# A change to a kernel

A Trainium2 kernel in raw Bass. Each change is traced through the code before it is run; then its result is given, and at the end why.

## The inputs

From the reference program:

~~~python
D_MODEL = 1024
BATCH = 1
SEQ = 256
DEPTH = 1
CHUNK = 64
Q_BLOCK = 128
N_MEM = 256
EPS = 1e-6
HG_HEADS = 4
HG_DK = 128
HG_DV = 128
HG_WIDTH = HG_HEADS * HG_DK
FOX_HEADS = 8
FOX_DH = 64
FOX_WIDTH = FOX_HEADS * FOX_DH
MEM_HEADS = 4
MEM_DH = 128
MEM_WIDTH = MEM_HEADS * MEM_DH
N_BRANCH = 3
D_FF = 2816
CONV_W = 3
IN_SPLITS = (HG_WIDTH, HG_WIDTH, HG_WIDTH, HG_WIDTH,
             FOX_WIDTH, FOX_WIDTH, FOX_WIDTH, FOX_HEADS,
             MEM_WIDTH, N_BRANCH * D_MODEL)
IN_COLS = 4 * HG_WIDTH + 3 * FOX_WIDTH + FOX_HEADS + MEM_WIDTH + N_BRANCH * D_MODEL
HEAD_DIM = 64
N_DIFF_HEADS = (D_MODEL // 2) // (2 * HEAD_DIM)
N_DIL_HEADS = (D_MODEL // 2) // HEAD_DIM
DIFF_WIDTH = N_DIFF_HEADS * 2 * HEAD_DIM
DIL_WIDTH = N_DIL_HEADS * HEAD_DIM
MIX_WIDTH = DIFF_WIDTH + DIL_WIDTH
D_FF_2 = 256 * ((8 * D_MODEL // 3 + 255) // 256)
DILATED_CONFIGS = ((128, 1), (512, 4), (2048, 16))
NUM_BUCKETS = 32
MAX_DISTANCE = 2048
_drawn_inputs = setup_inputs
def setup_inputs(seed=0):
    out = dict(first_inputs(seed))
    for name, value in second_inputs(seed + 1).items():
        if name != "x":
            out[name + "_2"] = value
    return out
def setup_inputs(seed=0):
    import zlib
    import numpy as np
    out = dict(_drawn_inputs(seed))
    spreads = {}
    factors = {'norm_mix_g': 3.459,
     'norm_mem_g': 8.0,
     'hgrn_lb_logits': 8.0,
     'hgrn_norm_g': 6.749,
     'fox_f_bias': 3.678,
     'fox_q_norm_g': 8.0,
     'fox_k_norm_g': 8.0,
     'mem_q_norm_g': 8.0,
     'mem_k_norm_g': 8.0,
     'norm_ffn_g': 11.135,
     'ffn_conv_b': 15.35,
     'ffn1_norm_2': 10.194,
     'lambda_q1_2': 200.0,
     'lambda_k2_2': 200.0,
     'ffn2_norm_2': 30.248,
     'mix_norm_2': 8.0,
     'lambda_k1_2': 64.0,
     'lambda_q2_2': 3.655,
     'subln_gain_2': 64.0,
     'rel_bias_2': 24.784}
    for name, (base, spread) in spreads.items():
        noise = np.random.default_rng([zlib.crc32(name.encode()), seed]).standard_normal(out[name].shape)
        drawn = base * np.exp(spread * noise) if base else spread * noise
        out[name] = __import__('jax').numpy.asarray(drawn.astype(out[name].dtype))
    for name, factor in factors.items():
        out[name] = (out[name] * factor).astype(out[name].dtype)
    return out
~~~

## The kernel

This version passes the check below. Parts that the changes do not touch are left out, as marked.

~~~python
import concourse.bass as bass
from concourse import mybir
from concourse.alu_op_type import AluOpType as ALU
from contextlib import ExitStack
F32 = mybir.dt.float32
F32R = mybir.dt.float32r
U8 = mybir.dt.uint8
I32 = mybir.dt.int32
ACT = mybir.ActivationFunctionType
AXX = mybir.AxisListType.X
EPS = 1e-6
ROOT = 1024 ** -0.5
BIG = 1e30
FF = 2816
HALVES = (1, 2, 4, 8, 16, 32, 64)
LEVELS = [[(b, 32, a, 32 - a) for b in range(0, 128, 32)] for a in HALVES[:5]] + [
    [(b, 32, 32, 32) for b in (0, 64)], [(0, 64, 64, 64)]]
C_ID, C_TRI, C_CM, C_FS = 0, 128, 256, 512
# ... lines 19 to 21 left out
EIGHT = tuple(range(8))
# ... lines 23 to 30 left out
        self.banks, self.n = banks, 0
    def take(self):
        self.n += 1
        return self.banks[(self.n - 1) % len(self.banks)]
class Tiles:
    def __init__(self):
        self.at, self.full, self.free = {}, [0] * 8, [0] * 8
    def take(self, key, b, full=True):
        before = self.free[b]
        self.full[b] += full
        self.free[b] += 1
        self.at[key] = (b, self.full[b], self.free[b])
        return before
class Count:
    def __init__(self, sem):
        self.sem, self.n = sem, 0
    def next(self):
        self.n += 1
        return self.sem, 1
    def now(self):
        return self.sem, self.n
def ffn_plan(f, wa, a0, wv, v0, wd):
    seq = []
    for j in range(12):
# ... lines 55 to 57 left out
        seq += [(("down", f, d), block(wd, 256 * d, 256, 0, 1024)) for d in downs]
    return seq
def cols(w, a, n=256):
    return w[0][:, a:a + n]
def block(w, r, nr, a, n):
# ... lines 63 to 75 stand in the diff
    plan += [(("mq", u), cols(w_in, 3592 + 256 * u)) for u in range(2)]
    branches = [[(("br", bi, u), block(I[name], 0, 512, 512 * u, 512)) for u in range(2)]
# ... lines 78 to 84 stand in the diff
    plan += ffn_plan(1, I["ffn1_w_gate_2"], 0, I["ffn1_w_up_2"], 0, I["ffn1_w_down_2"])
    for name, u, a in (("qa", 0, 0), ("ka", 0, 512), ("va", 0, 1024), ("qa", 1, 0), ("ka", 1, 512), ("va", 1, 1024),
                       ("qb", 0, 1536), ("kb", 0, 2048), ("qb", 1, 1536), ("kb", 1, 2048), ("vb", 0, 2560), ("vb", 1, 2560)):
        plan += [((name, u), cols(w_in2, a + 256 * u))]
    plan += wide_units(4, I["w_out_2"])
    plan += ffn_plan(2, I["ffn2_w_gate_2"], 0, I["ffn2_w_up_2"], 0, I["ffn2_w_down_2"])
    return plan
def v3(x):
    return x.rearrange("p (t n) -> p t n", t=2)
def heads(x, n):
    return x.rearrange("p (h d) -> p h d", h=n)
def build(nc, plan, I, out):
    ctx = ExitStack()
    with ctx:
        def sb(name, n, dt=F32, parts=128):
            return ctx.enter_context(nc.sbuf_tensor(name, [parts, n], dt))
        def sem(name):
            return ctx.enter_context(nc.semaphore(name))
# ... lines 103 to 111 left out
        BIGT = sb("BIGT", 6144)
        HG = sb("HG", 5 * 1024)
        Am, Ax = sb("Am", 1024), sb("Ax", 512)
        Iv, Sg, Vt, Vm = sb("Iv", 1024), sb("Sg", 1024), sb("Vt", 1024), sb("Vm", 1024)
        P = [sb(f"P{i}", 512) for i in range(2)]
# ... lines 117 to 120 left out
        F2 = sb("F2", 256)
        GT, masks, VT = sb("GT", 112), sb("masks", 6 * 32, U8), sb("VT", NROWS)
        ps = ctx.enter_context(nc.psum_tensor("ps", [128, 4096], F32))
        bank = [ps[:, 512 * i:512 * i + 512] for i in range(8)]
# ... lines 125 to 129 left out
        raw_in = [sem(f"raw_in{i}") for i in range(NR)]
        first_in = [sem(f"first_in{p}") for p in range(5)]
        w1_in = [sem(f"w1_in{p}") for p in range(2)]
        x_in, c_in, gt_in, vt_in, fb_in, lam_in, masks_in, mem_in, mt_in, gain_in, bias_in, out_st = (
            sem(n) for n in ("x_in", "c_in", "gt_in", "vt_in", "fb_in", "lam_in", "masks_in", "mem_in", "mt_in", "gain_in",
                             "bias_in", "out_st"))
        xt_hi, xt_lo, mt_hi, mt_lo = (sem(n) for n in ("xt_hi", "xt_lo", "mt_hi", "mt_lo"))
        w0_hi, w0_lo, w1_hi, w1_lo = (sem(n) for n in ("w0_hi", "w0_lo", "w1_hi", "w1_lo"))
# ... lines 138 to 143 stand in the diff
        f_sig, q_sig, q_made, g_sig, g_made = (sem(n) for n in ("f_sig", "q_sig", "q_made", "g_sig", "g_made"))
        am_clear, near_placed = sem("am_clear"), sem("near_placed")
        lb_sub, lb_exp, steps_set = sem("lb_sub"), sem("lb_exp"), sem("steps_set")
        lam_mul, lam_sum, lam_exp, lam_made = (sem(n) for n in ("lam_mul", "lam_sum", "lam_exp", "lam_made"))
        f_made, k_made, f_ln = (sem(n) for n in ("f_made", "k_made", "f_ln"))
        dec_sub, dec_exp, dec_mul = (sem(n) for n in ("dec_sub", "dec_exp", "dec_mul"))
        ch_sub, ch_exp, ch_mul = (sem(n) for n in ("ch_sub", "ch_exp", "ch_mul"))
        ho_sq, ho_sum, ho_rs, ya_made = (sem(n) for n in ("ho_sq", "ho_sum", "ho_rs", "ya_made"))
        lg_neg, lg_abs, lg_exp, lg_one, lg_ln, lf_made = (
            sem(n) for n in ("lg_neg", "lg_abs", "lg_exp", "lg_one", "lg_ln", "lf_made"))
        fk_made, fq_made = (sem(n) for n in ("fk_made", "fq_made"))
        lf_clear = sem("lf_clear")
        mem_sq, mem_rs, gate_sig = (sem(n) for n in ("mem_sq", "mem_rs", "gate_sig"))
        h_sq, h_sum, h_made = (sem(n) for n in ("h_sq", "h_sum", "h_made"))
        guard, pv_done, comb_made, share_made = sem("guard"), sem("pv_done"), sem("comb_made"), sem("share_made")
        bias_neg, bias_made = sem("bias_neg"), sem("bias_made")
        oa_sq, oa_sum, oa_done, sub_made = (sem(n) for n in ("oa_sq", "oa_sum", "oa_done", "sub_made"))
        mrg_fox, mrg_all, m_hi, m_lo = (sem(n) for n in ("mrg_fox", "mrg_all", "m_hi", "m_lo"))
# ... lines 162 to 165 left out
        ident = C[:, C_ID:C_ID + 128]
# ... lines 167 to 171 left out
        Q, K, G, E0, E1 = (HG[:, 1024 * j:1024 * j + 1024] for j in range(5))
# ... lines 173 to 177 left out
        first = BIGT[:, 0:4096].rearrange("p (k s n) -> p k s n", s=2, n=256)
# ... lines 179 to 204 left out
            return BIGT[:, n * 256:n * 256 + 256]
        U = {key: i for i, (key, _) in enumerate(plan)}
        NU = len(plan)
# ... lines 208 to 214 stand in the diff
        def free(key):
            return ps_free[at[key][0]], at[key][2]
        def emptied(key):
            return ps_free[at[key][0]], 1
# ... lines 219 to 222 left out
        def hT_at(k):
# ... lines 224 to 241 left out
        def yT_at(k):
# ... lines 243 to 255 left out
        def gain_col(g, k):
            return GT[:, 8 * g + k:8 * g + k + 1]
# ... lines 258 to 267 left out
        def pe_program(pe):
            W, T = Banks(0, 1), Banks(2, 3, 4, 5)
            WF, UP = Banks(0, 1, 6, 7), Banks(0, 6)
            def take(key, b, filled=True):
                before = tiles.take(key, b, filled)
                if before:
                    pe.wait_ge(ps_free[b], before)
                return bank[b]
            def weights(i):
                pe.wait_ge(w_lo, i + 1)
            def three(o, lw, rw, ks, first, last, ready=None):
# ... lines 279 to 295 stand in the diff
            def weight_left(i, n, o):
                s = i % NS
                return (lambda k: wh[s][:, k * n + o:k * n + o + 128], lambda k: wl[s][:, k * n + o:k * n + o + 128])
# ... lines 299 to 301 left out
            def weight_wide(i, r):
                s = i % NS
                return (lambda k: wh[s][:, (k - 4 * r) * 512:(k - 4 * r) * 512 + 512],
                        lambda k: wl[s][:, (k - 4 * r) * 512:(k - 4 * r) * 512 + 512])
            def left(src, m):
                return (lambda k: src(k)[0][:, m * 128:m * 128 + 128], lambda k: src(k)[1][:, m * 128:m * 128 + 128])
            def right(src):
                return (lambda k: src(k)[0], lambda k: src(k)[1])
            def rows_out(key, banks, mid=None):
# ... lines 311 to 313 left out
                for m in range(2):
                    ins = three(t[:, m * 256:m * 256 + 256], weight_left(i, 256, m * 128), right(hT_at),
                                EIGHT, True, True)
                    if m == 0 and mid:
                        mid()
                ins.then_inc(ps_full[b], 1)
                unit_end[i] = full(key)
# ... lines 321 to 334 stand in the diff
                weights(i)
                for m in range(2):
                    ins = three(t[:, m * 256:m * 256 + 256], left(src, m), weight_right(i, 256), EIGHT, True, True,
                                ready if m == 0 else None)
                    if m == 0 and mid:
# ... lines 340 to 345 stand in the diff
                if split:
                    turn_no[key] = len(turn_no) + 1
                for q in range(4):
                    k, m = 2 * p + q // 2, q % 2
                    ins = pe.transpose(t[:, q * 128:q * 128 + 128], src[:, m * n + k * 128:m * n + k * 128 + 128], ident)
# ... lines 351 to 357 stand in the diff
                pe.wait_ge(diag_made, 2 * k + 2)
                if k == 0:
                    pe.wait_ge(ones_set, 1)
                for m in range(2):
                    ins = pe.matmul(t[:, m * 128:m * 128 + 128], ones[:, :], diag[:, m * 128:m * 128 + 128], start=True,
                                    stop=True)
                ins.then_inc(ps_full[b], 1)
            def norm_pair(key0, key1, k):
                keys = (key0, key1)
                bs = [[WF.take(), WF.take()] for _ in range(2)]
                for half, ks in enumerate(((4, 5, 6, 7), (0, 1, 2, 3))):
                    for j in range(2):
                        i = U[keys[j]]
                        for m in range(2):
                            b = bs[j][m]
                            t = bank[b] if half else take(keys[j] + (m,), b)
# ... lines 374 to 380 stand in the diff
                                norm_turn(k, 0)
                                norm_turn(k, 1)
                        if half:
# ... lines 384 to 408 stand in the diff
            i_ff, b_ff = U["ff"], T.take()
            t_ff = take("ff", b_ff)
            i, bs = U["hf", 0], [WF.take(), WF.take()]
            ts = [take(("hf", 0, m), bs[m]) for m in range(2)]
            weights(i_ff)
            for n, ks in enumerate(PIECES):
# ... lines 415 to 417 left out
                if n == 4:
                    ins.then_inc(ps_full[b_ff], 1)
                pe.wait_ge(*((w0_lo, n + 1) if n < 4 else (w_lo, i + 1)))
                for m in range(2):
                    ins = three(ts[m][:, 0:256], weight_left(i, 256, m * 128), right(hT_at), ks, n == 0, n == 4)
                    if n == 4:
                        ins.then_inc(ps_full[bs[m]], 1)
# ... lines 425 to 427 left out
            for m in range(2):
                for n, ks in enumerate((EIGHT[0:4], EIGHT[4:8])):
                    if m == 0:
                        pe.wait_ge(*((w_lo, i + 1) if n else (w1_lo, 1)))
                    ins = three(t[:, m * 256:m * 256 + 256], weight_left(i, 256, m * 128), right(hT_at), ks, n == 0, n == 1)
            ins.then_inc(ps_full[b], 1)
# ... lines 434 to 449 stand in the diff
                pe.wait_ge(q_made, 2)
                t = take("kq", b)
# ... lines 452 to 455 left out
                ins.then_inc(ps_full[b], 1)
            def level_products(n):
# ... lines 458 to 465 left out
                ins.then_inc(ps_full[b], 1)
# ... lines 467 to 528 left out
            def pair_scores(i):
                bs = [T.take(), T.take()]
                ts = [take(("s", 1, i + j), bs[j]) for j in range(2)]
# ... lines 532 to 587 left out
                            ins.then_inc(pv_done, 1)
            def mem_values(i):
                h = i - 8
# ... lines 591 to 597 stand in the diff
                                    Vm[:, kb * 512 + h * 128:kb * 512 + h * 128 + 128],
                                    turned(0, i)[:, kb * 256:kb * 256 + 256], start=kb == 0, stop=kb == 1)
                ins.then_inc(pv_done, 1)
            def step(a, s=None, t=None, vs=()):
                if s is not None:
                    pair_scores(s) if a else scores(a, s)
                for v in vs:
                    if a == 0 and v >= 8:
                        mem_values(v)
                    elif a == 1 and v < 8:
                        values(a, v)
                    elif v % 2 == 0:
                        pair_values(a, v)
                if t is not None:
                    turns(a, t)
            def head_turn(name, u, src):
                pe.wait_ge(h_made, HEADS.index((name, u)) + 1)
                turn(("ht", name, u), src, u, 512, False)
            def branch(bi, u, half, src, ready=None):
                i, b = U["br", bi, u], W.take()
                t = take(("br", bi, u, half), b)
                if half == 0:
                    weights(i)
                for m in range(2):
                    o = (2 * half + m) * 128
                    ins = three(t[:, m * 256:m * 256 + 256], weight_left(i, 512, o), right(src), EIGHT[:4], True, True,
                                ready if m == 0 else None)
                ins.then_inc(ps_full[b], 1)
                unit_end[i] = full(("br", bi, u, half))
            def hT_c(k):
# ... lines 628 to 640 left out
            def other_fox_heads():
                step(0, None, 2, [0, 1])
                head_turn("fq", 1, E0)
                head_turn("fk", 1, E1)
            toks_out(("mq", 0), W, mid=other_fox_heads)
# ... lines 646 to 670 stand in the diff
            branch(1, 1, 0, hT_at)
            step(0, None, None, [11])
# ... lines 673 to 679 stand in the diff
            def stretch(key, t, m, ks):
                ins = three(t[:, :], left(yhT_at, m), weight_wide(U[key], key[3]), ks, ks[0] == 0, ks[-1] == 7)
                if ks[-1] == 7:
                    ins.then_inc(ps_full[at["out", key[1], key[2], m][0]], 1)
                if m == 1 and ks[-1] == 7:
                    unit_end[U[key]] = full(("out", key[1], key[2], 1))
                elif m == 1 and ks[-1] == 3:
                    ins.then_inc(half_done, 1)
                    half_count[0] += 1
                    unit_end[U[key]] = (half_done, half_count[0])
            def second_half(k):
                ts = begin_half(k, 0)
# ... lines 692 to 699 left out
            ts = begin_half(1, 1)
# ... lines 701 to 719 left out
                             j == 10 or (f, j, n) == (2, 9, 1))
            def down_begin(f, j):
                weights(U["down", f, j])
# ... lines 723 to 733 stand in the diff
                            ins = down_part(f, j - 1, n)
                        ins.then_inc(down_done, 1)
                        unit_end[U["down", f, j - 1]] = (down_done, 10 * f + j)
                if k_next is None:
# ... lines 738 to 745 left out
                for n in (2, 3, 0, 1):
                    down_part(f, 10, n).then_inc(ps_full[acc[n]], 1)
# ... lines 748 to 799 left out
            ts = begin_half(4, 1, W)
# ... lines 801 to 815 left out
        def act_program(act):
            seq = Count(a_seq)
            hi_next = [0]
            def hi_to(i):
                while hi_next[0] <= min(i, NU - 1):
# ... lines 821 to 823 left out
                    if j >= NS:
                        act.wait_ge(*unit_end[j - NS])
                    act.wait_ge(*raw_ready(j))
                    act.activation(wh[j % NS][:, 0:n], raw[j % NR][:, 0:n], ACT.Copy).then_inc(w_hi, 1)
            def begin(key, ahead=2):
                hi_to(U[key] + ahead)
            def turn_hi_part(key, hi, p, scale=1.0):
                act.wait_ge(*full(key))
                act.activation(hi[:, p * 512:p * 512 + 512], bank[at[key][0]][:, :], ACT.Copy,
                               scale=scale).then_inc(turn_hi, 1)
            def values_hi(key, done, hi, p):
                act.wait_ge(pv_done, done)
                act.activation(hi[:, p * 512:p * 512 + 512], bank[at[key][0]][:, :], ACT.Copy).then_inc(turn_hi, 1)
            def turn_hi_gained(key, p, g):
                act.wait_ge(*full(key))
                for j in range(2):
                    c = p * 512 + j * 256
                    act.activation(hTh[:, c:c + 256], bank[at[key][0]][:, j * 256:j * 256 + 256], ACT.Copy,
                                   scale=gain_col(g, 2 * p + j)).then_inc(*((turn_hi, 1) if j else seq.next()))
            def squares(k, half, ready=()):
                for m in range(2):
                    if ready:
                        act.wait_ge(*ready[m])
                    before = 4 * k + 2 * (1 - half) + m - 2
                    if before >= 0:
                        act.wait_ge(sq_made, before + 1)
                    act.activation(E0[:, m * 512:m * 512 + 512], X[:, m * 1024 + half * 512:m * 1024 + half * 512 + 512],
                                   ACT.Square, scale=ROOT, accum_out=stat[k][0][:, 2 * half + m:2 * half + m + 1]).then_inc(sq_made, 1)
            def toks_scaled(dst, key, rs, n=256):
                act.wait_ge(*full(key))
# ... lines 854 to 859 stand in the diff
            def norm_turns(k, hold):
                act.wait_ge(*x_ready(k, 0))
                act.wait_ge(*x_ready(k, 1))
                squares(k, 0)
                act.wait_ge(*unit_end[hold])
                for p in (0, 1):
                    turn_hi_gained(("n", k, p), p, k)
            rs0, mrs = stat[0][1], mstat[1]
            act.dma_start(GT[:, :], I["gains"]).then_inc(gt_in, 16)
            act.wait_ge(ones_set, 1)
            act.activation(lams, ones[:, 0:2], ACT.Copy).then_inc(*seq.next())
            act.wait_ge(gt_in, 16)
            for n, ks in enumerate(PIECES):
                act.wait_ge(first_in[n], 16)
                gained_hi(ks, 0, x_first, xt_hi)
                if n == 0:
                    act.activation(wh[0][:, 0:64], GT[:, 48:112], ACT.Copy).then_inc(w_hi, 1)
                act.activation(first_wide(wh[1], ks), first[:, ks[0]:ks[-1] + 1, 1, :],
                               ACT.Copy).then_inc(*((w0_hi, 1) if n < 4 else (w_hi, 1)))
            for p in range(2):
                c = slice(p * 1024, p * 1024 + 1024)
                act.wait_ge(w1_in[p], 16)
                act.activation(wh[2][:, c], raw[2][:, c], ACT.Copy).then_inc(*((w_hi, 1) if p else (w1_hi, 1)))
# ... lines 883 to 888 left out
            for u in range(2):
                s = E0[:, u * 512:u * 512 + 512]
                act.wait_ge(*free(("hf", 0, 1) if u == 0 else ("hf", 1)))
                act.activation(s, s, ACT.Sigmoid).then_inc(f_sig, 1)
            for u in range(2):
# ... lines 894 to 914 stand in the diff
            act.wait_ge(lg_one, 1)
            act.activation(ffa, ffa, ACT.Ln).then_inc(lg_ln, 1)
# ... lines 917 to 923 stand in the diff
                act.activation(E[n % 2], E[n % 2], ACT.Exp).then_inc(dec_exp, 1)
            def gate_sigmoid(j):
                g = BIGT[:, j * 1024:j * 1024 + 1024]
                act.wait_ge(*free(("gate", 2 * j + 1)))
                act.activation(g, g, ACT.Sigmoid).then_inc(gate_sig, 1)
            def mem_squares(half):
                act.wait_ge(mem_in, 16)
                for m in range(2):
                    if half or m:
                        act.wait_ge(mem_sq, 2 * half + m)
                    act.activation(Vm[:, 0:512], Hn[:, m * 1024 + half * 512:m * 1024 + half * 512 + 512], ACT.Square,
                                   accum_out=mstat[0][:, 2 * half + m:2 * half + m + 1]).then_inc(mem_sq, 1)
# ... lines 936 to 1018 left out
            act.wait_ge(*unit_end[U["mq", 1]])
# ... lines 1020 to 1024 left out
            begin(("mk", 0))
            act.wait_ge(mem_rs, 1)
            act.wait_ge(*full(("ht", "fk", 1)))
            head_norm("mk", 0, mrs, E1, sq_a)
# ... lines 1029 to 1039 stand in the diff
                values_hi(("fo", p), values_at(0, 4 * p + 3), hTh, p)
            exps(0, 10)
            exps(0, 11)
# ... lines 1043 to 1046 left out
            def merged_hi(p):
                h = (hTh if p > 1 else yTh)[:, p % 2 * 512:p % 2 * 512 + 512]
                act.wait_ge(mrg_all, p + 1)
                act.wait_ge(*unit_end[U["br", 1, 1] if p > 1 else U["br", 0, 1]])
                act.activation(h, merged[:, p * 512:p * 512 + 512], ACT.Copy).then_inc(m_hi, 1)
# ... lines 1052 to 1081 left out
            def ffn(f, k, yT_free, k_next):
                for j in range(11):
                    n = 11 * f + j
                    keys = (("up", f, j, 0), ("up", f, j, 1))
# ... lines 1086 to 1100 left out
                    if f == 0:
                        for m in range(2):
                            act.activation(c[:, m * 256:m * 256 + 256], g[:, m * 256:m * 256 + 256], ACT.Identity,
                                           scale=col("cw", 44 + 2 * j + m), bias=col("cb", 2 * j + m)).then_inc(cv_in, 1)
# ... lines 1105 to 1213 left out
        def dve_program(dve):
            seq = Count(v_seq)
            lo_next = [0]
            def lo_to(i):
                while lo_next[0] <= min(i, NU - 1):
                    j = lo_next[0]
                    lo_next[0] += 1
                    n = width(j)
                    dve.wait_ge(w_hi, j + 1)
                    dve.tensor_tensor(wl[j % NS][:, 0:n], raw[j % NR][:, 0:n], wh[j % NS][:, 0:n].bitcast(F32),
                                      ALU.subtract).then_inc(w_lo, 1)
            def lo_half(j, part):
                c = slice(part * 1024, part * 1024 + 1024)
                if part == 0:
                    dve.wait_ge(w_hi, j + 1)
                else:
                    lo_next[0] = j + 1
                dve.tensor_tensor(wl[j % NS][:, c], raw[j % NR][:, c], wh[j % NS][:, c].bitcast(F32),
                                  ALU.subtract).then_inc(*((w_lo, 1) if part else seq.next()))
            def begin(key, ahead=2):
                lo_to(U[key] + ahead)
            def turn_lo_part(key, hi, lo, p, scale=None):
                h, l, t = hi[:, p * 512:p * 512 + 512], lo[:, p * 512:p * 512 + 512], bank[at[key][0]]
                dve.wait_ge(turn_hi, turn_no[key])
                if scale is None:
                    ins = dve.tensor_tensor(l, t[:, :], h.bitcast(F32), ALU.subtract)
                else:
                    ins = dve.scalar_tensor_tensor(out=l, in0=t[:, :], scalar=scale, in1=h.bitcast(F32),
                                                   op0=ALU.mult, op1=ALU.subtract)
                ins.then_inc(*emptied(key))
            def turn_lo_gained(key, p, g):
                dve.wait_ge(turn_hi, turn_no[key])
                for j in range(2):
# ... lines 1247 to 1253 stand in the diff
                dve.wait_ge(*seq.now())
                dve.tensor_scalar(y.bitcast(I32), a.bitcast(I32), -0.5, MAGIC, ALU.mult, ALU.add).then_inc(*seq.next())
                for r in range(3):
                    dve.wait_ge(*seq.now())
                    dve.scalar_tensor_tensor(out=t, in0=y, scalar=-0.5, in1=y, op0=ALU.mult,
                                             op1=ALU.mult).then_inc(*seq.next())
                    dve.wait_ge(*seq.now())
                    dve.tensor_tensor(t, t, a, ALU.mult).then_inc(*seq.next())
                    dve.wait_ge(*seq.now())
                    dve.scalar_tensor_tensor(out=y, in0=t, scalar=1.5, in1=y, op0=ALU.add,
                                             op1=ALU.mult).then_inc(*(seq.next() if r < 2 else (rstd_made, 1)))
            def norm_end(k):
# ... lines 1266 to 1268 left out
                dve.wait_ge(rstd_made, k + 1)
# ... lines 1270 to 1320 left out
            for p in range(2):
                c = slice(p * 1024, p * 1024 + 1024)
                dve.wait_ge(*((w_hi, 3) if p else (w1_hi, 1)))
                dve.tensor_tensor(wl[2][:, c], raw[2][:, c], wh[2][:, c].bitcast(F32),
                                  ALU.subtract).then_inc(*((w_lo, 1) if p else (w1_lo, 1)))
            lo_next[0] = 3
            dve.wait_ge(*full("ff"))
            dve.tensor_copy(F2[0:8, 0:256], bank[at["ff"][0]][0:8, 0:256]).then_inc(*emptied("ff"))
# ... lines 1329 to 1335 left out
            for u in range(2):
                begin(("hq", u))
                s = Q[:, u * 512:u * 512 + 512]
# ... lines 1339 to 1349 stand in the diff
            dve.wait_ge(*seq.now())
            dve.tensor_tensor(lbe[:, 0:4], L0, lbm, ALU.subtract).then_inc(lb_sub, 1)
            dve.tensor_tensor(lbe[:, 4:8], L1, lbm, ALU.subtract).then_inc(lb_sub, 1)
            dve.wait_ge(lb_exp, 1)
            dve.tensor_tensor(lbm, lbe[:, 0:4], lbe[:, 4:8], ALU.add).then_inc(*seq.next())
            dve.wait_ge(*seq.now())
            dve.reciprocal(lbm, lbm).then_inc(*seq.next())
            dve.wait_ge(*seq.now())
            dve.tensor_tensor(lb, lbe[:, 0:4], lbm, ALU.mult).then_inc(*seq.next())
            dve.wait_ge(*seq.now())
# ... lines 1360 to 1362 left out
            dve.wait_ge(*seq.now())
# ... lines 1364 to 1375 left out
            def level_sub(n):
                half = HALVES[n]
# ... lines 1378 to 1391 left out
            def near_out(key, n, a):
                mk = masks[:, n * 32 + a:n * 32 + 32].unsqueeze(1).to_broadcast([128, 8, 32 - a])
# ... lines 1394 to 1417 left out
            def chunk_sub():
                g4, e4 = (x.rearrange("p (h c b) -> p h c b", h=4, b=64) for x in (G, E1))
                last = [g4[:, :, c, 63:64] for c in range(4)]
# ... lines 1421 to 1681 left out
            def ffn(f, k, scale, k_next):
                for j in range(11):
# ... lines 1684 to 1725 left out
                    if f == 0 and 6 <= j < 8:
                        dve.wait_ge(bias_neg, 4)
                        piece = heads(BIGT[:, j * 1024 - 4096:j * 1024 - 3072], 4)
                        dve.tensor_tensor(piece, piece, times.unsqueeze(1).to_broadcast([128, 4, 256]),
                                          ALU.subtract).then_inc(bias_made, 1)
                    o = j % 2 * 512
                    dve.wait_ge(y_hi, n + 1)
                    dve.tensor_tensor(yTl[:, o:o + 512], g[:, :], yTh[:, o:o + 512].bitcast(F32),
# ... lines 1734 to 1748 stand in the diff
            norm_pair(("qa", 0), 3)
            pair_scaled(QA[:, 0:512], ("qa", 0), -0.125)
            pair_scaled(KA[:, 0:512], ("ka", 0))
# ... lines 1752 to 2013 left out
def laid_out(inputs):
    import numpy as np
    I = {name: np.asarray(a) for name, a in inputs.items()}
    c, masks, row, times, log_times = constants()
    weights = weight_plan(I)
    plan = [(key, w.shape[0] // 128 * w.shape[1]) for key, w in weights]
# ... lines 2020 to 2038 left out
    first = np.stack([turned(I["x"][0]).reshape(128, 8, 256), units[1].reshape(128, 8, 256)], 2)
# ... lines 2040 to 2045 left out
def kernel(**inputs):
# ... lines 2047 to 2050 left out
    plan, laid = laid_out(inputs)
# ... lines 2052 to 2059 left out
~~~

## The check

Each version is built for the chip and then run in the instruction-level simulator with its race detector on. The run must end, and the outputs must be finite and agree with the reference within bounds. A version can fail by a data race, a semaphore race, a deadlock, NaN or inf, wrong values, a read of memory that it has not written, or a refusal by the build. The simulator fills memory that was never written with NaN and refuses most reads of bytes that still belong to an earlier tile.

## Change 1, to the kernel above

~~~diff
--- before.py
+++ after.py
@@ -63,13 +63,15 @@
     return w[0][r:r + nr, a:a + n]
 def wide_units(k, w):
     return [(("wo", k, c, r), block(w, 512 * r, 512, 512 * c, 512)) for c in (1, 0) for r in (0, 1)]
+def row_halves(name, w, a):
+    return [((name, r), block(w, 512 * r, 512, a, 512)) for r in range(2)]
 def weight_plan(I):
     w_in, w_in2 = I["w_in"], I["w_in_2"]
     plan = [("ff", cols(w_in, 3584, 8))]
     plan += [(("hf", u), cols(w_in, 512 + 256 * u)) for u in range(2)]
     plan += [(("hq", u), cols(w_in, 256 * u)) for u in range(2)]
-    plan += [(("hg", u), cols(w_in, 1536 + 256 * u)) for u in range(2)]
-    plan += [(("hi", u), cols(w_in, 1024 + 256 * u)) for u in range(2)]
+    plan += row_halves("hg", w_in, 1536)
+    plan += row_halves("hi", w_in, 1024)
     plan += [(("gate", u), cols(w_in, 4104 + 256 * u)) for u in range(12)]
     for u in range(2):
         plan += [((name, u), cols(w_in, a + 256 * u)) for name, a in (("fq", 2048), ("fk", 2560), ("fv", 3072))]
@@ -78,7 +80,7 @@
                 for bi, name in enumerate(("w_br_hgrn", "w_br_fox", "w_br_mem"))]
     plan += branches[0][:1]
     plan += [(("mk", u), cols(I["mem_kv_w"], 256 * u)) for u in range(2)]
-    plan += [(("mv", u), cols(I["mem_kv_w"], 512 + 256 * u)) for u in range(2)]
+    plan += row_halves("mv", I["mem_kv_w"], 512)
     plan += branches[0][1:] + branches[1] + branches[2]
     plan += wide_units(1, I["w_out"])
     plan += ffn_plan(0, I["ffn_w_up"], 0, I["ffn_w_up"], FF, I["ffn_w_down"])
@@ -138,6 +140,7 @@
         ps_full = [sem(f"ps_full{b}") for b in range(8)]
         ps_free = [sem(f"ps_free{b}") for b in range(8)]
         w_hi, w_lo, turn_hi, down_done, half_done = (sem(n) for n in ("w_hi", "w_lo", "turn_hi", "down_done", "half_done"))
+        turn_lo_half = sem("turn_lo_half")
         rstd_made, diag_made, ones_set = (sem(n) for n in ("rstd_made", "diag_made", "ones_set"))
         sq_made = sem("sq_made")
         a_seq, v_seq, p_seq = sem("a_seq"), sem("v_seq"), sem("p_seq")
@@ -208,7 +211,7 @@
         tiles = Tiles()
         at = tiles.at
         unit_end = {}
-        turn_no = {}
+        turn_no, first_half = {}, {}
         half_count = [0]
         def full(key):
             return ps_full[at[key][0]], at[key][1]
@@ -279,17 +282,17 @@
                 (lh, ll), (rh, rl) = lw, rw
                 for k in ks:
                     for j, (l, r) in enumerate(((lh, rh), (lh, rl), (ll, rh))):
-                        if j == 0 and ready is not None and (k == ks[0] or k % 2 == 0):
+                        if j == 0 and ready is not None and ready(k) is not None:
                             pe.wait_ge(*ready(k))
                         ins = pe.matmul(o, l(k), r(k), start=first and k == ks[0] and j == 0,
                                         stop=last and k == ks[-1] and j == 2)
                 return ins
-            def crossed(o, lw, ks, first, last, ready=None):
-                lh, ll = lw
+            def wide(o, lh, ks, first, ready=None):
                 for k in ks:
-                    if ready is not None and (k == ks[0] or k % 2 == 0):
+                    if ready is not None:
                         pe.wait_ge(*ready(k))
                     pe.matmul(o, lh(k), hT_both(k), start=first and k == ks[0], stop=False)
+            def narrow(o, ll, ks, last):
                 for k in ks:
                     ins = pe.matmul(o[:, 256:512], ll(k), hT_at(k)[0], start=False, stop=last and k == ks[-1])
                 return ins
@@ -321,14 +324,30 @@
             def take_two(key):
                 b = UP.take()
                 return b, [take(key, b), take(key + ("x",), b + 1, False)]
-            def up_out(key):
-                i = U[key]
-                b, ts = take_two(key)
-                weights(i)
-                for m in range(2):
-                    ins = crossed(ts[m], weight_left(i, 256, m * 128), EIGHT, True, True)
-                ins.then_inc(ps_full[b], 1)
-                unit_end[i] = full(key)
+            def up_each(*keys):
+                for key in keys:
+                    b, ts = take_two(key)
+                    pe.wait_ge(w_hi, U[key] + 1)
+                    for m in range(2):
+                        wide(ts[m], weight_left(U[key], 256, m * 128)[0], EIGHT, True)
+                    weights(U[key])
+                    for m in range(2):
+                        ins = narrow(ts[m], weight_left(U[key], 256, m * 128)[1], EIGHT, True)
+                    ins.then_inc(ps_full[b], 1)
+                    unit_end[U[key]] = full(key)
+            def up_both(*keys):
+                bs, ts = [0, 0], [None, None]
+                for j in range(2):
+                    bs[j], ts[j] = take_two(keys[j])
+                    pe.wait_ge(w_hi, U[keys[j]] + 1)
+                    for m in range(2):
+                        wide(ts[j][m], weight_left(U[keys[j]], 256, m * 128)[0], EIGHT, True)
+                for j in range(2):
+                    weights(U[keys[j]])
+                    for m in range(2):
+                        ins = narrow(ts[j][m], weight_left(U[keys[j]], 256, m * 128)[1], EIGHT, True)
+                    ins.then_inc(ps_full[bs[j]], 1)
+                    unit_end[U[keys[j]]] = full(keys[j])
             def toks_out(key, banks, src=hT_at, ready=None, mid=None):
                 i, b = U[key], banks.take()
                 t = take(key, b)
@@ -340,6 +359,23 @@
                         mid()
                 ins.then_inc(ps_full[b], 1)
                 unit_end[i] = full(key)
+            def toks_halves(name, banks, mids):
+                bs = [banks.take(), banks.take()]
+                for r in range(2):
+                    i = U[name, r]
+                    weights(i)
+                    for m in range(2):
+                        t = bank[bs[m]] if r else take((name, m), bs[m])
+                        ins = three(t[:, :], left(hT_at, m), weight_wide(i, r), EIGHT[4 * r:4 * r + 4], r == 0, r == 1)
+                        if r:
+                            ins.then_inc(ps_full[bs[m]], 1)
+                        elif m == 1:
+                            ins.then_inc(half_done, 1)
+                            half_count[0] += 1
+                            unit_end[i] = (half_done, half_count[0])
+                        if (r, m) in mids:
+                            mids[r, m]()
+                unit_end[i] = full((name, 1))
             def turn(key, src, p, n, split=True):
                 b = T.take()
                 t = take(key, b)
@@ -351,7 +387,10 @@
                 ins.then_inc(ps_full[b], 1)
             def norm_turn(k, p):
                 pe.wait_ge(*x_ready(k, p))
+                first_half[k, p] = len(first_half) + 1
                 turn(("n", k, p), X, p, 1024)
+            def turned_low(k, k2):
+                return free(("n", k, k2 // 2)) if k2 % 2 else (turn_lo_half, first_half[k, k2 // 2])
             def spread(k):
                 b = T.take()
                 t = take(("rb", k), b)
@@ -374,7 +413,7 @@
                             if not half and m == 0:
                                 weights(i)
                             ins = three(t[:, 0:256], weight_left(i, 256, m * 128), right(hT_at), ks, half == 0, half == 1,
-                                        (lambda k2: free(("n", k, k2 // 2))) if j == 0 and m == 0 else None)
+                                        (lambda k2: turned_low(k, k2)) if j == 0 and m == 0 else None)
                             if half:
                                 ins.then_inc(ps_full[b], 1)
                             if not half and j == 0 and m == 1:
@@ -384,25 +423,33 @@
                             unit_end[i] = full(keys[j] + (1,))
                         if half and j == 0:
                             spread(k)
-            def up_pair(key0, key1, k):
-                keys, bs, ts = (key0, key1), [0, 0], [None, None]
-                for half, ks in enumerate(((4, 5, 6, 7), (0, 1, 2, 3))):
-                    for j in range(2):
-                        i = U[keys[j]]
-                        if not half:
-                            bs[j], ts[j] = take_two(keys[j])
-                            weights(i)
-                        for m in range(2):
-                            ins = crossed(ts[j][m], weight_left(i, 256, m * 128), ks, half == 0, half == 1,
-                                          (lambda k2: free(("n", k, k2 // 2))) if j == 0 and m == 0 else None)
-                        if half:
-                            ins.then_inc(ps_full[bs[j]], 1)
-                            unit_end[i] = full(keys[j])
-                        if not half and j == 0:
-                            norm_turn(k, 0)
-                            norm_turn(k, 1)
-                        if half and j == 0:
-                            spread(k)
+            def up_pair(keys, k):
+                bs, ts = [0, 0], [None, None]
+                def highs(j, ks, first):
+                    for m in range(2):
+                        wide(ts[j][m], weight_left(U[keys[j]], 256, m * 128)[0], ks, first,
+                             (lambda k2: turned_low(k, k2)) if j == 0 and m == 0 else None)
+                def lows(j, ks, last):
+                    weights(U[keys[j]])
+                    for m in range(2):
+                        ins = narrow(ts[j][m], weight_left(U[keys[j]], 256, m * 128)[1], ks, last)
+                    if last:
+                        ins.then_inc(ps_full[bs[j]], 1)
+                        unit_end[U[keys[j]]] = full(keys[j])
+                for j in range(2):
+                    bs[j], ts[j] = take_two(keys[j])
+                    pe.wait_ge(w_hi, U[keys[j]] + 1)
+                    highs(j, EIGHT[4:], True)
+                    if j == 0:
+                        norm_turn(k, 0)
+                        norm_turn(k, 1)
+                lows(0, EIGHT[4:], False)
+                lows(1, EIGHT[4:], False)
+                highs(0, EIGHT[:4], False)
+                lows(0, EIGHT[:4], True)
+                spread(k)
+                highs(1, EIGHT[:4], False)
+                lows(1, EIGHT[:4], True)
             pe.wait_ge(ones_set, 1)
             for n in range(9):
                 pe.matmul(bank[5][:, 0:128], ones[:, :], ones[:, :], start=True, stop=True)
@@ -434,16 +481,15 @@
             unit_end[i] = full(("hf", 1))
             rows_out(("hq", 0), WF)
             rows_out(("hq", 1), T, mid=lambda: spread(0))
-            for u in range(2):
-                toks_out(("hg", u), WF)
-            toks_out(("hi", 0), WF)
-            b = T.take()
-            t = take("fft", b)
-            pe.wait_ge(*free("ff"))
-            for m in range(2):
-                ins = pe.transpose(t[:, m * 8:m * 8 + 8], F2[0:8, m * 128:m * 128 + 128], ident[0:8, 0:8])
-            ins.then_inc(ps_full[b], 1)
-            toks_out(("hi", 1), WF)
+            toks_halves("hg", WF, {})
+            def forget_turn():
+                b = T.take()
+                t = take("fft", b)
+                pe.wait_ge(*free("ff"))
+                for m in range(2):
+                    ins = pe.transpose(t[:, m * 8:m * 8 + 8], F2[0:8, m * 128:m * 128 + 128], ident[0:8, 0:8])
+                ins.then_inc(ps_full[b], 1)
+            toks_halves("hi", WF, {(0, 0): forget_turn})
             def own_products():
                 b = T.take()
                 pe.wait_ge(k_made, 1)
@@ -591,7 +637,7 @@
                 if h % 2 == 0:
                     take(("mo", h // 2), 6 + h // 2, False)
                     turn_no["mo", h // 2] = len(turn_no) + 1
-                    pe.wait_ge(*free(("mv", h // 2)))
+                    pe.wait_ge(*free(("mv", 1)))
                 pe.wait_ge(*free(("t", 0, i)))
                 for kb in range(2):
                     ins = pe.matmul(bank[6 + h // 2][:, h % 2 * 256:h % 2 * 256 + 256],
@@ -646,25 +692,24 @@
             step(0, 4, 3)
             toks_out(("mq", 1), W, mid=lambda: step(0, 5, None, [2, 3]))
             step(0, 6, 4)
-            branch(0, 0, 0, yT_at, lambda k: free(("rd", k // 2)))
+            branch(0, 0, 0, yT_at, lambda k: free(("rd", k // 2)) if k % 2 == 0 else None)
             step(0, 7, 5)
             branch(0, 0, 1, yT_at)
             step(0, None, 6, [4, 5])
-            toks_out(("mk", 0), W, ready=lambda k: (mt_lo, k + 2), mid=lambda: step(0, None, 7))
+            toks_out(("mk", 0), W, ready=lambda k: (mt_lo, k + 1), mid=lambda: step(0, None, 7))
             head_turn("mq", 0, E0)
             head_turn("mq", 1, E0)
             step(0, None, None, [6, 7])
             toks_out(("mk", 1), W)
-            toks_out(("mv", 0), W, mid=lambda: head_turn("mk", 0, E1))
-            step(0, 8)
-            toks_out(("mv", 1), W, mid=lambda: step(0, 9))
+            toks_halves("mv", W, {(0, 0): lambda: head_turn("mk", 0, E1), (0, 1): lambda: step(0, 8),
+                                  (1, 0): lambda: step(0, 9)})
             head_turn("mk", 1, E1)
             step(0, None, 8)
             branch(0, 1, 0, yT_at)
             step(0, 10, 9)
             branch(0, 1, 1, yT_at)
             step(0, 11, None, [8])
-            branch(1, 0, 0, hT_at, lambda k: free(("fo", k // 2)))
+            branch(1, 0, 0, hT_at, lambda k: free(("fo", k // 2)) if k % 2 == 0 else None)
             step(0, None, 10, [9])
             branch(1, 0, 1, hT_at)
             step(0, None, 11, [10])
@@ -673,7 +718,7 @@
             branch(1, 1, 1, hT_at)
             for u in range(2):
                 for half in range(2):
-                    branch(2, u, half, hT_c, (lambda k: free(("mo", k // 2))) if (u, half) == (0, 0) else None)
+                    branch(2, u, half, hT_c, (lambda k: free(("mo", k // 2)) if k % 2 == 0 else None) if (u, half) == (0, 0) else None)
             def begin_half(k, c, banks=T):
                 bs = [banks.take(), banks.take()]
                 return [take(("out", k, c, m), bs[m]) for m in range(2)]
@@ -723,11 +768,13 @@
                 pe.wait_ge(y_lo, 11 * f + j + 1)
             def ffn(f, k, k_next):
                 for j in range(11):
+                    keys = ("up", f, j, 0), ("up", f, j, 1)
                     if j == 0:
-                        up_pair(("up", f, 0, 0), ("up", f, 0, 1), k)
+                        up_pair(keys, k)
+                    elif j == 10 or (j == 9 and k_next is None):
+                        up_each(*keys)
                     else:
-                        up_out(("up", f, j, 0))
-                        up_out(("up", f, j, 1))
+                        up_both(*keys)
                     if 1 <= j < (9 if k_next is None else 10):
                         down_begin(f, j - 1)
                         for n in range(4):
@@ -854,6 +901,10 @@
                 t = bank[at[key][0]]
                 act.activation(dst[:, 0, :], t[:, 0:n], ACT.Copy, scale=rs[:, 0:1]).then_inc(*seq.next())
                 act.activation(dst[:, 1, :], t[:, n:2 * n], ACT.Copy, scale=rs[:, 1:2]).then_inc(*emptied(key))
+            def half_scaled(dst, name, m, rs):
+                act.wait_ge(*full((name, m)))
+                act.activation(dst[:, m * 512:m * 512 + 512], bank[at[name, m][0]][:, :], ACT.Copy,
+                               scale=rs[:, m:m + 1]).then_inc(*emptied((name, m)))
             def gained_hi(ks, g, src, made):
                 for k in ks:
                     act.activation(hTh[:, k * 256:k * 256 + 256], src(k), ACT.Copy, scale=gain_col(g, k)).then_inc(made, 1)
@@ -894,21 +945,18 @@
                 begin(("hq", u))
                 act.wait_ge(*free(("hq", u)))
                 act.activation(E1[:, u * 512:u * 512 + 512], Q[:, u * 512:u * 512 + 512], ACT.Sigmoid).then_inc(q_sig, 1)
-            for u in range(2):
-                begin(("hg", u))
-                s = v3(Sg[:, :])[:, :, u * 256:u * 256 + 256]
-                if u == 0:
-                    act.wait_ge(rstd_made, 1)
-                toks_scaled(s, ("hg", u), rs0)
-                act.wait_ge(*seq.now())
-                act.wait_ge(*free(("hg", u)))
-                act.activation(v3(P[u][:, :]), s, ACT.Sigmoid).then_inc(g_sig, 1)
+            for r in range(2):
+                begin(("hg", r))
+            act.wait_ge(rstd_made, 1)
+            for m in range(2):
+                half_scaled(Sg, "hg", m, rs0)
+                act.wait_ge(*free(("hg", m)))
+                act.activation(P[m][:, :], Sg[:, m * 512:m * 512 + 512], ACT.Sigmoid).then_inc(g_sig, 1)
             act.wait_ge(lb_sub, 2)
             act.activation(lbe, lbe, ACT.Exp).then_inc(lb_exp, 1)
             act.wait_ge(lam_sum, 1)
             act.activation(lams, lams, ACT.Exp).then_inc(lam_exp, 1)
             begin(("hi", 0))
-            toks_scaled(v3(Iv[:, :])[:, :, 0:256], ("hi", 0), rs0)
             toks_scaled(v3(ffx), "fft", rs0, 8)
             act.wait_ge(lg_abs, 1)
             act.activation(ffa, ffa, ACT.Exp, scale=-1.0).then_inc(lg_exp, 1)
@@ -917,7 +965,8 @@
             act.wait_ge(f_made, 1)
             act.activation(E1, E0, ACT.Ln).then_inc(f_ln, 1)
             begin(("hi", 1))
-            toks_scaled(v3(Iv[:, :])[:, :, 256:512], ("hi", 1), rs0)
+            for m in range(2):
+                half_scaled(Iv, "hi", m, rs0)
             begin(("gate", 0))
             def level(n):
                 act.wait_ge(dec_sub, 2 * n + 2)
@@ -1029,11 +1078,11 @@
             begin(("mk", 1))
             head_norm("mk", 1, mrs, E1, sq_a)
             begin(("mv", 0))
-            toks_scaled(v3(Vm[:, :])[:, :, 0:256], ("mv", 0), mrs)
             exps(0, 8)
             begin(("mv", 1))
             exps(0, 9)
-            toks_scaled(v3(Vm[:, :])[:, :, 256:512], ("mv", 1), mrs)
+            for m in range(2):
+                half_scaled(Vm, "mv", m, mrs)
             begin(("br", 0, 1))
             act.wait_ge(*unit_end[U["mv", 1]])
             for p in range(2):
@@ -1247,7 +1296,7 @@
                     c = slice(p * 512 + j * 256, p * 512 + j * 256 + 256)
                     dve.scalar_tensor_tensor(out=hTl[:, c], in0=bank[at[key][0]][:, j * 256:j * 256 + 256],
                                              scalar=gain_col(g, 2 * p + j), in1=hTh[:, c].bitcast(F32), op0=ALU.mult,
-                                             op1=ALU.subtract).then_inc(*(emptied(key) if j else seq.next()))
+                                             op1=ALU.subtract).then_inc(*(emptied(key) if j else (turn_lo_half, 1)))
             def rstd_pair(s0, s1, y):
                 a, t = (x[:, 0:2] for x in scratch_v)
                 dve.scalar_tensor_tensor(out=a, in0=s0, scalar=EPS, in1=s1, op0=ALU.add, op1=ALU.add).then_inc(*seq.next())
@@ -1339,11 +1388,12 @@
                 rows_scaled(s, ("hq", u))
                 dve.wait_ge(q_sig, u + 1)
                 dve.tensor_tensor(s, s, E1[:, u * 512:u * 512 + 512], ALU.mult).then_inc(q_made, 1)
-            for u in range(2):
-                begin(("hg", u))
-                s = v3(Sg[:, :])[:, :, u * 256:u * 256 + 256]
-                dve.wait_ge(g_sig, u + 1)
-                dve.tensor_tensor(s, s, v3(P[u][:, :]), ALU.mult).then_inc(g_made, 1)
+            for r in range(2):
+                begin(("hg", r))
+            for m in range(2):
+                s = Sg[:, m * 512:m * 512 + 512]
+                dve.wait_ge(g_sig, m + 1)
+                dve.tensor_tensor(s, s, P[m][:, :], ALU.mult).then_inc(g_made, 1)
             L0, L1 = VT[:, ROWS["lb"]:ROWS["lb"] + 4], VT[:, ROWS["lb"] + 4:ROWS["lb"] + 8]
             dve.wait_ge(vt_in, 16)
             dve.tensor_tensor(lbm, L0, L1, ALU.max).then_inc(*seq.next())
@@ -1734,15 +1784,18 @@
                                       ALU.subtract).then_inc(y_lo, 1)
                 if k_next is None:
                     return
-                begin(("down", f, 9))
+                following = U["down", f, 10] + 1
+                if f:
+                    lo_to(following)
                 x_part(f, 2, scale)
                 x_part(f, 3, scale)
-                lo_half(U["down", f, 10] + 2, 0)
+                lo_half(following + f, 0)
                 x_part(f, 0, scale)
                 turn_lo_gained(("n", k_next, 2), 2, k_next)
                 turn_lo_gained(("n", k_next, 3), 3, k_next)
                 x_part(f, 1, scale)
-                lo_half(U["down", f, 10] + 2, 1)
+                lo_half(following + f, 1)
+                lo_to(following + 1)
             project(1)
             ffn(0, 1, 1.0, 2)
             ffn(1, 2, 0.5, 3)
~~~

### Trace

1. Hunks in order.
 - `weight_plan`: hg, hi and mv become row halves, blocks of 512x512.
 - New semaphore `turn_lo_half` and dict `first_half`.
 - `three`: `ready` may return None and is asked at every k.
 - `crossed` splits into `wide` and `narrow`; `up_out` becomes `up_each`/`up_both`.
 - New `toks_halves`, on two banks.
 - `norm_turn` numbers first halves; `turned_low` picks the semaphore.
 - `up_pair` is reordered.
 - PE calls for hg, hi, fft and mv change; `mem_values` waits on `("mv", 1)`; branch and mk lambdas change.
 - ACT: `half_scaled`; Sg, P, Iv and Vm are filled by token half.
 - DVE: `turn_lo_half` increment; Sg product by m; the tail of `ffn`.

2. Layout. A unit `block(w, 512*r, 512, a, 512)` has width 512//128*512 = 2048, equal to the old 1024//128*256. `weight_wide(i, r)` indexes `(k - 4*r)*512`; with r=1, k runs 4..7, giving offsets 0..1536, in range. Plan length and unit positions stay, so `raw[2]` and the w1 special cases (unit 2 is hf 1) are unaffected. `left(hT_at, m)` gives 128 tokens as lhsT and the weights 512 columns: output [128,512] fp32, exactly one bank.

3. Accumulation in `toks_halves`. At r=0, `first` is True, so k=0, j=0 starts each m in its own bank. At r=1 `first` is False and `last` True. The groups of m=0 and m=1 are open together, but in different banks; the Trainium skill's PSUM page says a first-matmul flag clears only its own 2 KiB bank. `full` is incremented once per tile at r=1, matching one `take` each. No bits are lost.

4. Does `half_done` disturb `stretch`? It takes values 1 (hg), 2 (hi), 3 (mv), and `stretch` continues from `half_count[0]`, storing the running value in `unit_end`. Printed uses are all relative. Consistent.

5. Slots and order at hg. At least three weight slots exist (`wh[2]`); take NS=3 as the tight case. ACT `begin(("hg", 0))` reaches hi 0 and waits unit_end of hq 1. `begin(("hg", 1))` reaches hi 1 and waits unit_end of hg 0, i.e. `half_done` 1, from PE after r=0. That needs w_lo of hg 0, which DVE makes in `begin(("hq", 0))` (ahead 2) at the latest. DVE does not need hg's sigmoid first. No cycle. `begin(("hi", 0))` reaches gate 0 and waits full("hg",1), after r=1, whose w_lo DVE supplies before waiting on `g_sig`.

6. Iv moves after `f_ln`. WF banks: hg and hi each take two, as the old four units did, so rotation stays. The bank of hi m=0 now empties after `f_made`. Could PE block on it before producing what `f_made` needs? fft is transposed at mid (0,0), before any gate; the printed lb chain is DVE/ACT. Old hi 1 already emptied after that point. The remaining f lines are left out; no printed line makes a loop.

7. Sg. `half_scaled(Sg, "hg", m, rs0)` writes Sg[:, 512m..] and increments ps_free; `act.wait_ge(*free(("hg", m)))` then orders the sigmoid's read, though the seq wait is gone: there is only one write now. P[m] is 512 wide, and DVE waits `g_sig` m+1. The rstd wait is kept, once, before both. `v3` and the new slices name the same bytes overall, so all 1024 columns are filled. The later readers of Sg and Iv are left out.

8. mv. Banks 0 and 1 are held by mv while steps 8 and 9 run. ACT does exps 8, exps 9, then empties both. exps 8 comes from scores at mid (0,1), exps 9 from mid (1,0). PE reaches (1,0) with w_lo of mv 1. ACT `begin(("mv", 1))` reaches br 1 0 and (NS=3) waits unit_end of mv 0, i.e. `half_done` 3, incremented before mid (0,1). No cycle. The next W take, `branch(0, 1, 0)`, waits on ACT work that PE has already fed.

9. Does `free(("mv", 1))` cover Vm m=0? Head h now reads columns of both token halves. ACT writes m=0 before m=1, and the skill calls ScalarE strict FIFO, with updates firing on completion. The old `toks_scaled` likewise signalled only on its second write. Scratch use of Vm by `mem_squares` precedes `mem_rs`, waited at mk 0. Closed.

10. hT reuse after mv: ACT waits `unit_end[U["mv", 1]]` = full("mv",1), the last matmul at r=1, m=1. That covers every hTh read.

11. `ready` changes. mk: `(mt_lo, k + 1)` per k, max 8, the same top value as the old k=6 wait of 8. The branch lambdas return None at odd k; even k waits the pair's turn, covering both.

12. `turned_low`. For even k2 it waits `(turn_lo_half, first_half[...])`; DVE increments that on j=0 only, which writes columns p*512..+255, i.e. k=2p. For odd k2 it waits the emptied turn, from j=1. Is numbering the same on both engines? The printed DVE tail turns 2 then 3, and `up_pair` turns 0 then 1; `turn_no` already relies on one shared order. hTh is complete because DVE waited turn_hi, given on ACT's second half. Removing a v_seq count is harmless: `Count` follows actual calls.

13. `up_pair`. ts[m] are separate banks. `wide` starts at k=4 only; later `wide` has first=False; `narrow` never starts, adding to columns 256:512 where bits are set. `ready` sits on j=0, m=0 of each half, and key 1's matmuls follow on PE. `wide` reads only wh after w_hi; `narrow` reads wl after `weights`. full is given with last=True, once per key. `spread` keeps its place between the keys' second halves.

14. `up_both`, j=1, a middle j, j=9. It takes pairs 0/1 and 6/7; each waits on the previous j's release, made by ACT/DVE iteration j-1. Needs w_hi of up j 1 before key 0 finishes: the printed plan has the ups first and a two-unit lookahead. With NS=3 and from j=2 on, up j 1 needs unit_end of up j-1 1, already done; the next unit needs a down completed in PE loop j-1 (at j=1 the two need up 0 0 and up 0 1). No mutual wait.

15. DVE tail. f=1: `lo_to(following)` is qa 0, then lo_half on following+1 = ka 0, as before; the last `lo_to` is empty. f=0: lo_to is skipped and lo_half acts on following itself. Question: is lo_next already at following? The order is up 10 0, up 10 1, down 9, down 10 (old `begin(("down", f, 9))` reached down 10 + 1). A begin on up 10 1 would reach down 10, but the loop's begins are left out. Given that, part 1 sets lo_next to following+1 and `lo_to(following + 1)` makes the next unit. Width is 2048, two parts of 1024.

16. Is f=0's delayed w_lo a deadlock? PE's first need is `lows(0, EIGHT[4:])`, after norm_turn 0 and 1, which need x_part 0 and 1. DVE does x_part 0, turns 2 and 3, x_part 1, then part 1, then lo_to. PE's `wide` on k 4..7 needs only w_hi and turns 2, 3. `lows(1)` needs the final lo_to, which waits only w_hi from ACT; the old code needed that earlier still. Closed.

17. Weighing. No printed line gives a fault. The riskiest new access is `wide` reading hT_both at even k after half a turn; `(turn_lo_half, 1)` on j=0 closes it. Residual risk lies in unseen waits on hi and the unseen lookahead of the f=0 tail. The forecast is that the version passes.

Verdict before the run: it passes the check (chance of passing: 79 in 100).

### Result

The version passed the check. It also gave the right result on a Trainium2 chip.

## Why change 1 passed

A near version failed with a data race:

~~~text
PsumBankConflict: PSUM bank conflict (core 0): DVE READ(ps) and the earlier Activation READ(ps) both use PSUM bank 2, partitions 0-31, and nothing orders them: the earlier instruction is Activation instruction #183 and engine DVE is only synchronized with Activation instructions through #182.
Prior Instruction I-7136 : ACT Activation out=[dt.float32r@hT_set+1280:[[4096, 128], [1, 256]]] in=[dt.float32@ps_set+1280:[[4096, 128], [1, 256]], 0, dt.float32@GT_set+13:[[112, 128], [1, 1]], 0] func=ActivationFunctionType.Copy  update:S[turn_hi]++1
[cut]
~~~

From that version to this one (the hunks that bear on the fault; 5 others are left out):

~~~diff
--- before.py
+++ after.py
@@ -141,5 +141,5 @@
         ps_free = [sem(f"ps_free{b}") for b in range(8)]
         w_hi, w_lo, turn_hi, down_done, half_done = (sem(n) for n in ("w_hi", "w_lo", "turn_hi", "down_done", "half_done"))
-        turn_hi_half, turn_lo_half = sem("turn_hi_half"), sem("turn_lo_half")
+        turn_lo_half = sem("turn_lo_half")
         rstd_made, diag_made, ones_set = (sem(n) for n in ("rstd_made", "diag_made", "ones_set"))
         sq_made = sem("sq_made")
@@ -887,5 +887,5 @@
                     c = p * 512 + j * 256
                     act.activation(hTh[:, c:c + 256], bank[at[key][0]][:, j * 256:j * 256 + 256], ACT.Copy,
-                                   scale=gain_col(g, 2 * p + j)).then_inc(turn_hi if j else turn_hi_half, 1)
+                                   scale=gain_col(g, 2 * p + j)).then_inc(*((turn_hi, 1) if j else seq.next()))
             def squares(k, half, ready=()):
                 for m in range(2):
@@ -1292,6 +1292,6 @@
                 ins.then_inc(*emptied(key))
             def turn_lo_gained(key, p, g):
+                dve.wait_ge(turn_hi, turn_no[key])
                 for j in range(2):
-                    dve.wait_ge(*((turn_hi, turn_no[key]) if j else (turn_hi_half, first_half[g, p])))
                     c = slice(p * 512 + j * 256, p * 512 + j * 256 + 256)
                     dve.scalar_tensor_tensor(out=hTl[:, c], in0=bank[at[key][0]][:, j * 256:j * 256 + 256],
~~~

The near version broke at the half-turn handover. PE now starts even k after DVE's j=0 piece, through `(turn_lo_half, 1)`, so it is tempting to start that DVE piece after ACT's j=0 copy as well.

Both 256-column pieces of a turn lie in one PSUM bank. The version keeps `dve.wait_ge(turn_hi, turn_no[key])` before the loop, and ACT raises `turn_hi` only on its second copy. DVE therefore reads the bank after both ACT reads have ended.

The near version waited at j=0 on `turn_hi_half`, raised by ACT's first copy. Its message names an ACT read at `ps_set+1280` (bank 2, second 256 columns), output `hT_set+1280` (p=2, j=1) and gain column 13 (8*1+5). DVE was synchronized only "through #182". The DVE instruction is not printed; it is likely the j=0 `scalar_tensor_tensor` of the same turn, reading other columns of the same bank.

The deciding rule is the message's bank-and-partition rule, and the Trainium skill's PSUM page agrees: a ScalarE read against a VectorE read of one bank and quadrant collides, at disjoint columns too. By that page the near version would be at risk on a chip (not run).

On PE, even k waits until ACT and DVE have finished columns `k * 256` to `k * 256 + 255`, while DVE's j=1 write goes to the next 256; the bodies of `hT_at` and `hT_both`, which choose what PE reads, are left out.

The trace in hindsight. The forecast was right. Step 12 named the right wait, "hTh is complete because DVE waited turn_hi", but used it only for SBUF data. It did not test the ACT and DVE reads of one bank, and step 17 credited `(turn_lo_half, 1)` on the PE side instead.

Step 14 is false in "the printed plan has the ups first": the loop body of `ffn_plan` is left out, and only the appending of the downs is printed. Its slot argument, and the unit order and lookahead in steps 15 and 16, rest on left-out lines. Steps 6 and 7 mark theirs. The "now" in step 9 misleads: the read `Vm[:, kb * 512 + h * 128:kb * 512 + h * 128 + 128]` is unchanged and took both token halves before too; what is new is that the two halves come from two tiles, so the wait must cover both.

The pass settles the doubts of step 17, the unseen hi waits and the f=0 tail, for this build.

To carry over. When a handover is split into halves of one PSUM tile, check which engines read the bank at once, not only which columns each needs: ScalarE and VectorE reads of one bank and quadrant must be ordered.
